# A change to a kernel

A Trainium2 kernel in raw Bass. Each change is traced through the code before it is run; then its result is given, and at the end why.

## The inputs

From the reference program:

~~~python
D_MODEL = 1024
BATCH = 1
SEQ = 256
DEPTH = 2
DEC_BATCH = 8
DEC_SEQ = 8
PAST_LEN = 2048
PAGE_SIZE = 128
N_A_LAYERS = DEPTH // 2
N_B_LAYERS = DEPTH - N_A_LAYERS
FFN_DIM = 2816
GDN_HEADS = 8
GDN_DK = 128
GDN_DV = 128
GDN_QK_DIM = GDN_HEADS * GDN_DK
GDN_V_DIM = GDN_HEADS * GDN_DV
GDN_CONV_DIM = 2 * GDN_QK_DIM + GDN_V_DIM
GDN_IN_DIM = GDN_CONV_DIM + GDN_V_DIM + 2 * GDN_HEADS
CONV_W = 4
GDN_CHUNK = 64
MLA_HEADS = 8
Q_LORA = 512
KV_LORA = 256
NOPE_DIM = 128
ROPE_DIM = 64
V_HEAD_DIM = 128
QK_HEAD_DIM = NOPE_DIM + ROPE_DIM
ROPE_THETA = 10000.0
Q_BLOCK = 128
EPS = 1e-6
kernel_name = "yoco_gdn_mla_macaron_decode_step"
~~~

The reference program's inputs, by name, type and shape:

~~~text
x_prompt: float32 [1, 256, 1024]
x_sample: float32 [8, 8, 1024]
state_gdn: float32 [1, 8, 8, 128, 128]
state_conv: float32 [1, 8, 3, 3072]
cache_ckv: float32 [160, 128, 256]
cache_kpe: float32 [160, 128, 64]
page_table: int32 [8, 16]
norm_pre: float32 [2, 3, 1024]
norm_post: float32 [2, 3, 1024]
ffn_in: float32 [2, 2, 1024, 5632]
ffn_out: float32 [2, 2, 2816, 1024]
gdn_w_in: float32 [1, 1024, 4112]
gdn_conv_w: float32 [1, 4, 3072]
gdn_dt_bias: float32 [1, 8]
gdn_a_log: float32 [1, 8]
gdn_norm: float32 [1, 128]
gdn_w_out: float32 [1, 1024, 1024]
mla_kvin_norm: float32 [1024]
mla_w_dkv: float32 [1024, 320]
mla_kv_norm: float32 [256]
mla_w_uk: float32 [256, 1024]
mla_w_uv: float32 [256, 1024]
mla_w_dq: float32 [1, 1024, 512]
mla_q_norm: float32 [1, 512]
mla_w_uq: float32 [1, 512, 1536]
mla_w_o: float32 [1, 1024, 1024]
~~~

## The kernel

This version passes the check below. Parts that the changes do not touch are left out, as marked.

~~~python
from contextlib import ExitStack
import numpy as np
import concourse.bass as bass
from concourse import mybir
from concourse.alu_op_type import AluOpType as ALU
ACT = mybir.ActivationFunctionType
AX = mybir.AxisListType
F32 = mybir.dt.float32
F32R = mybir.dt.float32r
I32 = mybir.dt.int32
P = 128
D_MODEL, SEQ, DEC_B, DEC_S = 1024, 256, 8, 8
FFN_DIM, HEADS, CONV_W = 2816, 8, 4
PAST, PAGE, KV_LORA, ROPE, NOPE, Q_LORA = 2048, 128, 256, 64, 128, 512
NSMP = DEC_B * DEC_S
TOK = SEQ + NSMP
KT = D_MODEL // P
HT = FFN_DIM // P
CHUNK = 16 * P
EPS = 1e-6
SCALE = (NOPE + ROPE) ** -0.5
NPAGES = DEC_B * (PAST // PAGE)
SEQ_PAGES = PAST // PAGE
# ... lines 24 to 30 left out
BASE, NCHUNK = {}, 0
for _name, _n in PARTS:
    BASE[_name] = NCHUNK
# ... lines 34 to 84 left out
def build(nc, io):
    ctx = ExitStack()
    with ctx:
        def sb(name, shape, dt=F32, where=ctx):
            return where.enter_context(nc.sbuf_tensor(name, shape, dt))
        def sem(name):
            return ctx.enter_context(nc.semaphore(name))
        raw = [sb(f"raw{i}", [P, CHUNK]) for i in range(2)]
# ... lines 93 to 112 left out
        ctok = sb("ctok", [P, 3, KV_LORA])
# ... lines 114 to 140 left out
        ctx.enter_context(nc.sbuf_tensor("arena_end", [P, AW], F32))
        psum = ctx.enter_context(nc.psum_tensor("psum", [P, 8, 512], F32))
        bank = [psum[:, i, :] for i in range(8)]
# ... lines 144 to 148 left out
        hi_ready, lo_ready, chunk_done = sem("hi_ready"), sem("lo_ready"), sem("chunk_done")
# ... lines 150 to 160 left out
        def load_chunk(sp, c0, pair=0):
            c = c0 + 2 * pair
            if c0 >= 2:
                sp.wait_ge(lo_ready, c - 1)
            sp.dma_start(raw[c0 % 2][:, :], io["wts"][bass.ds(c, 1), :, :].rearrange("a p n -> p (a n)")) \
              .then_inc(raw_landed[c0 % 2], 16)
        def split_hi(act, c0, pair=0):
            if isinstance(pair, int) and c0 + 2 * pair >= NCHUNK:
                return
            act.wait_ge(raw_landed[c0 % 2], 16 * (c0 // 2 + 1) + 16 * pair)
            if c0 >= 2:
                act.wait_ge(chunk_done, c0 + 2 * pair - 1)
            act.activation(w_hi[c0 % 2][:, :], raw[c0 % 2][:, :], ACT.Copy).then_inc(hi_ready, 1)
        def split_lo(eng, c0, pair=0):
            if isinstance(pair, int) and c0 + 2 * pair >= NCHUNK:
                return
            eng.wait_ge(hi_ready, c0 + 2 * pair + 1)
            eng.wait_ge(lo_ready, c0 + 2 * pair)
            eng.tensor_tensor(w_lo[c0 % 2][:, :], raw[c0 % 2][:, :], w_hi[c0 % 2][:, :].bitcast(F32),
                              ALU.subtract).then_inc(lo_ready, 1)
# ... lines 181 to 193 left out
        def dense_pair(pe, c0, outs0, outs1, first, stat_q):
            pe.wait_ge(hi_ready, c0 + 1)
            pe.wait_ge(lo_ready, c0 + 1)
            def low(k):
                pe.wait_ge(h_lo_ready, first + k + 1)
                for n, o in enumerate(outs0):
                    last = pe.matmul(o, wtile(w_hi, c0, n * KT + k), h_lo[:, k, :], start=False, stop=(k == KT - 1))
                if k == KT - 1:
                    last.then_inc(chunk_done, 1)
                for n, o in enumerate(outs1):
                    pe.matmul(o, wtile(w_hi, c0 + 1, n * KT + k), h_lo[:, k, :], start=False, stop=False)
# ... lines 205 to 278 left out
        def residual_dve(dve, s, pre=None, q=0, c1=None):
            def scale(m):
# ... lines 281 to 284 left out
            def low(m):
                if pre is not None:
                    low_dve(dve, pre[0], m, pre[1])
# ... lines 288 to 341 left out
        def keep_busy(pe, n, b, width=512):
            src = con[:, COFF["level"]:COFF["level"] + width] if width > P else ones[:, 0:width]
            for _ in range(n):
                pe.matmul(bank[b][:, 0:width], ones[:, :], src, start=True, stop=True)
# ... lines 346 to 611 left out
        def gdn_in_dve(dve):
# ... lines 613 to 647 left out
            def front(i, t, c0, pair=0):
                dve.wait_ge(chunk_done, c0 + 2 * pair + 1)
                for n in range(2):
                    b = bank[2 * (c0 % 2) + n]
                    one = pre[:, bass.ds(t + n, 1), :].rearrange("p a n -> p (a n)")
                    dve.tensor_tensor(one[:, 3:3 + SEQ], b[:, 0:SEQ], r_pre[:, 0:SEQ], ALU.mult).then_inc(pre_ready, 1)
# ... lines 654 to 667 left out
            def silu(i, t):
                for n in range(2):
# ... lines 670 to 672 left out
                    dve.tensor_tensor(one[:, 0:SEQ], arena[:, c:c + SEQ], arena[:, e:e + SEQ], ALU.mult).then_inc(qkv_ready, 1)
# ... lines 674 to 691 left out
            for z in range(5):
                if z < 4:
                    dve.wait_ge(chunk_done, BASE["z"] + z + 1)
# ... lines 695 to 703 left out
        def gdn_in_pool(pool):
# ... lines 705 to 710 left out
            pool.tensor_copy(pack[:, :, 0, :], pre[:, :, SEQ:SEQ + 3]).then_inc(packed, 1)
# ... lines 712 to 716 left out
            pool.dma_start(at(A_PRE, G * DEC_B * P), io["s0"][0]).then_inc(s0_landed, 16)
# ... lines 718 to 740 left out
        def qk_act(act, z):
            if z == 1:
                act.wait_ge(stat_done, STATS["qk"])
                act.activation(q_row, bank[4][0:NQK, 0:TOK], ACT.Ln, bias=epsc[0:NQK, :]).then_inc(ln_done, 1)
                act.wait_ge(ln_done, STATS["qk"])
                act.activation(q_row, q_row, ACT.Exp, scale=-0.5).then_inc(qk_r, 1)
        def qk_dve(dve, z):
# ... lines 748 to 754 left out
            else:
                for t in range(8 * (z - 2), 8 * (z - 2) + 8):
                    dve.wait_ge(factor_wide, t + 1)
                    scale = P ** -0.5 if t < HEADS else 1.0
# ... lines 759 to 761 left out
        def core_pe(pe, g):
# ... lines 763 to 860 left out
            for i in range(G):
# ... lines 862 to 865 left out
                last = pe.matmul(so[:, i, 0, :], VB[2][0:NSMP, i, :], U(QM, i, 2), start=False, stop=False,
                                 skip_group_check=True)
# ... lines 868 to 910 left out
        def core_act(act, g):
            for i in range(G):
                act.wait_ge(gr_done, G * g + i + 1)
                act.activation(EG[:, i, :], bank[i][:, 0:TOK], ACT.Exp).then_inc(eg_ready, 1)
            act.wait_ge(dt_diff, 3 * G * (g + 1))
            act.activation(DT[:, :, 0:SEQ], DT[:, :, 0:SEQ], ACT.Exp).then_inc(dt_exp, 1)
            act.activation(DT[0:NSMP, :, SEQ:TOK], DT[0:NSMP, :, SEQ:TOK], ACT.Exp).then_inc(dt_exp, 1)
# ... lines 918 to 934 left out
            act.activation(NW1, e(0, P), ACT.Copy).then_inc(e_act, 1)
            act.wait_ge(e_pe, NE_PE * g + 3)
            act.activation(NQ(g)[:, :, 0, :], e(2, NSMP), ACT.Copy).then_inc(e_act, 1)
            act.wait_ge(e_pe, NE_PE * g + 4)
            act.activation(S1, e(3, P), ACT.Copy).then_inc(e_act, 1)
# ... lines 940 to 943 left out
            act.activation(o_row, bank[7][0:G, 0:TOK], ACT.Ln, scale=1 / P, bias=epsc[0:G, :]).then_inc(ln_done, 1)
            act.wait_ge(ln_done, STATS[f"o{g}"])
            act.activation(o_row, o_row, ACT.Exp, scale=-0.5).then_inc(o_r, 1)
        def core_dve(dve, g):
# ... lines 948 to 979 left out
            dve.tensor_copy(EGL[:, g, :, :], EG[:, :, SEQ - 1:TOK:DEC_S]).then_inc(pad_ready, 1)
        def core_dve2(dve, g):
# ... lines 982 to 1009 left out
            dve.tensor_copy(y[:, hs, P:SEQ], e(1, P)).then_inc(e_dve, 1)
# ... lines 1011 to 1054 left out
        def core_dve_qg(dve, g):
            dve.wait_ge(eg_ready, G * (g + 1))
            dve.wait_ge(tk_done, 3 * (g + 1))
            for i in range(G):
                dve.tensor_tensor(QG1(g)[:, i, :], qkvz[:, G * g + i, P:SEQ], EG[:, i, P:SEQ], ALU.mult).then_inc(qg_ready, 1)
                dve.tensor_tensor(NQ(g)[:, i, 1, :], qkvz[:, G * g + i, SEQ:TOK], EG[:, i, SEQ:TOK], ALU.mult) \
                   .then_inc(qg_ready, 1)
        def core_pool(pool, g):
# ... lines 1063 to 1079 left out
            for i in range(G):
                pool.tensor_tensor(S0[:, i, :, :], S0[:, i, :, :],
                                   EGL[:, g, i, 1:9].unsqueeze(2).to_broadcast([P, DEC_B, P]), ALU.mult).then_inc(s0_decayed, 1)
# ... lines 1083 to 1085 left out
            pool.dma_start(io["sgs"][g], at(A_PRE, G * DEC_B * P)).then_inc(ss_out, 16)
            if g + 1 < NG:
                pool.wait_ge(ss_out, 16 * (g + 1))
                pool.dma_start(at(A_PRE, G * DEC_B * P), io["s0"][g + 1]).then_inc(s0_landed, 16)
# ... lines 1090 to 1092 left out
        def gout_act(act):
# ... lines 1094 to 1096 left out
            for h in range(HEADS):
                act.activation(h_hi[:, h, :], y[:, h, :], ACT.Copy).then_inc(oh_ready, 1)
# ... lines 1099 to 1123 left out
        def next_high(act, m):
            act.activation(h2_hi[:, m, :], x[:, m, :], ACT.Identity, scale=gpre(3)(m)).then_inc(h_hi_ready, 1)
# ... lines 1126 to 1137 left out
        def kv_dve(dve):
# ... lines 1139 to 1143 left out
            dve.wait_ge(chunk_done, c + 1)
            for ct in range(2):
                dve.tensor_tensor(ckvT[:, ct, :], bank[5 + ct][:, 0:TOK], r_pre[:, :], ALU.mult).then_inc(kv_taken, 1)
            dve.wait_ge(chunk_done, c + 2)
            dve.tensor_tensor(kp_raw, bank[7][0:ROPE, 0:TOK], r_pre[0:ROPE, :], ALU.mult).then_inc(kv_taken, 1)
# ... lines 1149 to 1151 left out
            dve.tensor_tensor(kp_c, kp_raw, cc("cos", TOK, ROPE), ALU.mult).then_inc(kv_step, 1)
# ... lines 1153 to 1158 left out
            dve.tensor_tensor(kp_s, bank[5][0:ROPE, 0:TOK], cc("sin", TOK, ROPE), ALU.mult).then_inc(kv_step, 1)
# ... lines 1160 to 1165 left out
        NP = DEC_B // 2
        QP = 4
        NQT = SEQ_PAGES // QP
        NUN = NP * NQT
        HP = PAGE // 2
        PGW = 2 * P + HP
        UW = QP * 2 * PGW
        CW_ = QP * 2 * 2 * P
        NTS = 3
        qlat = marena[:, 0:16 * TOK].rearrange("p (c h t) -> p c h t", c=2, h=HEADS)
        o_ = 16 * TOK
        uoff = [h_plain[:, 0:UW], h_plain[:, UW:2 * UW], marena[:, o_:o_ + UW]]
        slot = [u.rearrange("p (g s n) -> p g s n", g=QP, s=2) for u in uoff]
        qd = marena[:, o_:o_ + 4 * TOK].rearrange("p (t n) -> p t n", t=4)
        o_ += UW
        plain = marena[:, o_:o_ + CW_].rearrange("p (g s c) -> p g s c", g=QP, s=2)
        o_ += CW_
# ... lines 1183 to 1192 stand in the diff
        pst = ssx
        sn = r_post[:, 0:NP * NSMP]
        oacc = [sqx[p][:, 0:KV_LORA] for p in range(NP)]
        ust = lambda i, j: lnv[:, 8 * i + j:8 * i + j + 1]
        nst = lambda j, p=0, n=1: lnv[:, 128 + 4 * j + p:128 + 4 * j + p + n]
        aland = [sem(f"aland{i}") for i in range(NTS)]
        bland = [sem(f"bland{i}") for i in range(NTS)]
        (dq_taken, dq_sq, dq_sum, dq_n, qn_hi, qn_lo, qp_taken, qp_rot, qp_step, qpe_ready, qnh, qnl, uk_done,
         qlat_ready, ctok_t, ctok_ready) = (sem(n) for n in (
             "dq_taken", "dq_sq", "dq_sum", "dq_n", "qn_hi", "qn_lo", "qp_taken", "qp_rot", "qp_step",
             "qpe_ready", "qnope_hi", "qnope_lo", "uk_done", "qlat_ready", "ctok_t", "ctok_ready"))
        (ps_done, ps_masked, ps_max, ps_exp, ps_norm, pt_done, pt_taken, po_done, po_hi, po_lo) = (sem(n) for n in (
            "ps_done", "ps_masked", "ps_max", "ps_exp", "ps_norm", "pt_done", "pt_taken", "po_done", "po_hi", "po_lo"))
        (q_packed, n_scores, n_stat, n_exp, n_tr, n_trt, n_pv, n_acc) = (sem(n) for n in (
            "q_packed", "new_scores", "new_stat", "new_exp", "new_transposed", "new_t_taken", "new_values",
            "new_acc"))
        (s_done, s_mx, s_exp, s_alpha, s_tr, s_trt, c_tr, c_dve, c_act, pv_page, s_l, s_o, s_nrm, s_ot, s_hi, s_lo) = (
            sem(n) for n in ("scores_done", "unit_max", "numerators", "unit_alpha", "num_transposed", "num_t_taken",
                             "page_transposed", "plain_dve", "plain_act", "values_page", "denominator", "values_merged",
                             "out_normed", "out_transposed", "out_hi", "out_lo"))
        qlat0_ready = sem("qlat0_ready")
        uv_done = sem("uv_done")
        PU = [(h, qt) for h in range(HEADS) for qt in range(2)]
        def mla_q_pe(pe):
# ... lines 1217 to 1233 left out
            dense_in(pe, c, 0, 4, 4, [bank[n][:, 0:TOK] for n in range(4)], q_hi, q_lo).then_inc(chunk_done, 1)
            pe.wait_ge(ctok_ready, 3)
            dense_in(pe, c + 1, 0, 4, 4, [bank[4 + n][:, 0:TOK] for n in range(4)], q_hi, q_lo).then_inc(chunk_done, 1)
            pe.wait_ge(qnl, 4)
            dense_in(pe, c + 2, 0, 4, 4, [bank[n][:, 0:TOK] for n in range(4)], q_hi, q_lo).then_inc(chunk_done, 1)
            c = BASE["uk"]
            pe.wait_ge(hi_ready, c + 1)
            pe.wait_ge(lo_ready, c + 1)
            pe.wait_ge(qnl, 8)
            for h in range(HEADS):
# ... lines 1244 to 1247 left out
                for ct in range(2):
                    b = (2 * h + ct + 4) % 8
                    if h >= 4:
                        pe.wait_ge(qlat_ready, 2 * (h - 4) + 2)
# ... lines 1252 to 1260 left out
            last.then_inc(chunk_done, 1)
        def mla_q_act(act):
            c = BASE["dq"]
            for j in range(2):
                split_hi(act, c + 2 + j)
# ... lines 1266 to 1272 left out
            for t in range(4):
                act.wait_ge(dq_n, t + 1)
                act.activation(ol_hi[:, 8 + t, :], qd[:, t, :], ACT.Copy).then_inc(qn_hi, 1)
            c = BASE["uq"]
            for half_ in range(2):
                act.wait_ge(chunk_done, c + 1 + half_)
                for n in range(4):
                    act.activation(ol_hi[:, 4 * half_ + n, :], bank[4 * half_ + n][:, 0:TOK], ACT.Copy).then_inc(qnh, 1)
                split_hi(act, c + 2 + half_)
            act.wait_ge(chunk_done, c + 3)
            for n in range(4):
                act.activation(y[:, n, :], bank[n][:, 0:TOK], ACT.Copy).then_inc(qp_taken, 1)
            split_hi(act, c + 4)
# ... lines 1286 to 1292 stand in the diff
            for j in range(2):
                dve.wait_ge(chunk_done, c + j + 1)
                for n in range(2):
                    dve.tensor_tensor(qd[:, 2 * j + n, :], bank[2 * j + n][:, 0:TOK], r_pre[:, :], ALU.mult) \
                       .then_inc(dq_taken, 1)
                split_lo(dve, c + 2 + j)
                if j == 0:
                    dve.wait_ge(dq_sq, 2)
# ... lines 1301 to 1306 left out
            dve.tensor_copy(ctok[:, 0:2, :], bank[6][:, :].rearrange("p (u c) -> p u c", u=2)).then_inc(ctok_ready, 2)
            dve.tensor_copy(ctok[0:NSMP, 2, :], bank[7][0:NSMP, 0:KV_LORA]).then_inc(ctok_ready, 1)
# ... lines 1309 to 1317 left out
            for half_ in range(2):
                for n in range(4):
                    h = 4 * half_ + n
                    dve.wait_ge(qnh, h + 1)
                    dve.tensor_tensor(ol_lo[:, h, :], bank[h][:, 0:TOK], ol_hi[:, h, :].bitcast(F32), ALU.subtract) \
                       .then_inc(qnl, 1)
                split_lo(dve, c + 2 + half_)
            for n in range(4):
                dve.wait_ge(qp_taken, n + 1)
                dve.tensor_tensor(y[:, 4 + n, :], y[:, n, :], cc("cos", TOK), ALU.mult).then_inc(qp_step, 1)
            for n in range(4):
# ... lines 1329 to 1335 stand in the diff
                else:
                    dve.wait_ge(chunk_done, BASE["uk"] + 1)
                dve.wait_ge(qlat0_ready, h + 1)
                dve.tensor_copy(qlat[:, 1, h, :], bank[(2 * h + 5) % 8][:, 0:TOK]).then_inc(qlat_ready, 2)
                n, q = h // 2, h % 2
# ... lines 1341 to 1348 stand in the diff
            nk, qs = (qt + 1) * P, slice(qt * P, (qt + 1) * P)
            if n >= 1:
                pe.wait_ge(ps_masked, n + n // 2)
            o = bank[PS_BANK][:, 0:nk]
            pe.matmul(o, qlat[:, 0, h, qs], ckvT[:, 0, 0:nk], start=True, stop=False)
            pe.matmul(o, qlat[:, 1, h, qs], ckvT[:, 1, 0:nk], start=False, stop=False)
            pe.matmul(o, qpe[:, h, qs], kpeT[:, 0:nk], start=False, stop=True).then_inc(ps_done, 1)
        def p_numerators_pe(pe, m):
# ... lines 1357 to 1372 stand in the diff
                    last = pe.matmul(bank[PO_BANK][:, ct * P:(ct + 1) * P], ctok[:, kt, ct * P:(ct + 1) * P],
                                     pt_[m % 2][:, kt, :], start=(kt == 0), stop=(kt == qt))
            last.then_inc(po_done, 1)
        def p_exp_act(act, n):
            nk = (PU[n][1] + 1) * P
            act.wait_ge(ps_max, 2 * n + 2)
            act.activation(ps_[n % 4][:, 0:nk], ps_[n % 4][:, 0:nk], ACT.Exp, scale=SCALE,
                           bias=pst[:, 4 * n + 1:4 * n + 2], accum_out=pst[:, 4 * n + 2:4 * n + 3]).then_inc(ps_exp, 1)
        def p_transposed_act(act, m):
            qt = PU[m][1]
            act.wait_ge(pt_done, m + 1)
            if m >= 2:
                act.wait_ge(po_done, m - 1)
            act.activation(pt_[m % 2][:, 0:qt + 1, :],
                           bank[PP_BANK][:, 0:(qt + 1) * P].rearrange("p (k q) -> p k q", k=qt + 1), ACT.Copy) \
               .then_inc(pt_taken, 1)
        def p_high_act(act, m):
            h, qt = PU[m]
            act.wait_ge(po_done, m + 1)
            act.activation(ol_hi[:, 2 * h:2 * h + 2, qt * P:(qt + 1) * P],
                           bank[PO_BANK][:, 0:2 * P].rearrange("p (c q) -> p c q", c=2), ACT.Copy).then_inc(po_hi, 1)
        def p_mask_dve(dve, n):
            h, qt = PU[n]
            nk = (qt + 1) * P
            dve.wait_ge(ps_done, n + 1)
            if n >= 4:
                dve.wait_ge(pt_done, n - 3)
            dst, src = ps_[n % 4], bank[PS_BANK]
            if qt:
                dve.tensor_copy(dst[:, 0:P], src[:, 0:P]).then_inc(ps_masked, 1)
            dve.tensor_tensor(dst[:, nk - P:nk], src[:, nk - P:nk], cc("causal", P), ALU.add).then_inc(ps_masked, 1)
            dve.wait_ge(ps_masked, n + 1 + (n + 1) // 2)
            dve.tensor_reduce(pst[:, 4 * n:4 * n + 1], dst[:, 0:nk], AX.X, ALU.max).then_inc(ps_max, 1)
            dve.wait_ge(ps_max, 2 * n + 1)
            dve.tensor_scalar(pst[:, 4 * n + 1:4 * n + 2], pst[:, 4 * n:4 * n + 1], -SCALE, None, ALU.mult) \
               .then_inc(ps_max, 1)
        def p_norm_dve(dve, m):
            nk = (PU[m][1] + 1) * P
            dve.wait_ge(ps_exp, m + 1)
            dve.reciprocal(pst[:, 4 * m + 3:4 * m + 4], pst[:, 4 * m + 2:4 * m + 3]).then_inc(ps_norm, 1)
            dve.wait_ge(ps_norm, 2 * m + 1)
            dve.tensor_scalar(ps_[m % 4][:, 0:nk], ps_[m % 4][:, 0:nk], pst[:, 4 * m + 3:4 * m + 4], None, ALU.mult) \
               .then_inc(ps_norm, 1)
        def p_low_dve(dve, m):
            h, qt = PU[m]
            dve.wait_ge(po_hi, m + 1)
            dve.tensor_tensor(ol_lo[:, 2 * h:2 * h + 2, qt * P:(qt + 1) * P],
                              bank[PO_BANK][:, 0:2 * P].rearrange("p (c q) -> p c q", c=2),
                              ol_hi[:, 2 * h:2 * h + 2, qt * P:(qt + 1) * P].bitcast(F32), ALU.subtract).then_inc(po_lo, 1)
        def new_scores_pe(pe):
            pe.wait_ge(q_packed, 4)
            ks = slice(SEQ, TOK)
            for p in range(NP):
                o = bank[V_BANK][:, p * NSMP:(p + 1) * NSMP]
                pe.matmul(o, qpk[:, 0, p, :], ckvT[:, 0, ks], start=True, stop=False)
# ... lines 1428 to 1443 stand in the diff
            act.wait_ge(n_stat, 3)
            for p in range(NP):
                act.activation(sn[:, p * NSMP:(p + 1) * NSMP], sn[:, p * NSMP:(p + 1) * NSMP], ACT.Exp, scale=SCALE,
# ... lines 1447 to 1453 stand in the diff
            dve.wait_ge(n_scores, 1)
            dve.tensor_tensor(sn, bank[V_BANK][:, 0:NP * NSMP], cc("smask", NP * NSMP), ALU.add).then_inc(n_stat, 1)
            dve.wait_ge(n_stat, 1)
            dve.tensor_reduce(nst(0, 0, NP), sn.rearrange("p (b k) -> p b k", b=NP), AX.X, ALU.max).then_inc(n_stat, 1)
            dve.wait_ge(n_stat, 2)
# ... lines 1459 to 1467 stand in the diff
            pe.wait_ge(aland[i % NTS], 16 * QP * (i // NTS + 1))
# ... lines 1469 to 1487 stand in the diff
            for g in range(QP):
                last = pe.transpose(bank[T_BANK][:, g * P:(g + 1) * P], pbuf[i % 2][:, g * P:(g + 1) * P], ident)
            last.then_inc(s_tr, 1)
        def page_plain_pe(pe, i, g):
            if g == 0:
                pe.wait_ge(c_dve, 2 * i) if i else None
                if i and i % NQT == 1 and i > NQT:
                    pe.wait_ge(s_lo, 2 * (i // NQT))
            elif g == 1:
                pe.wait_ge(c_act, 2 * i) if i else None
            elif g == 2:
                pe.wait_ge(c_dve, 2 * i + 1)
            else:
                pe.wait_ge(c_act, 2 * i + 1)
            for s in range(2):
                for w in range(2):
                    o = (2 * s + w) * P
                    last = pe.transpose(bank[C_BANK[g % 2]][:, o:o + P], slot[i % NTS][:, g, s, w * P:(w + 1) * P], ident)
            last.then_inc(c_tr, 1)
        def values_pe(pe, i):
            pe.wait_ge(s_trt, i + 1)
            pe.wait_ge(c_dve, 2 * (i + 1))
            pe.wait_ge(c_act, 2 * (i + 1))
            pe.wait_ge(s_o, i) if i else pe.wait_ge(n_acc, NP)
            for g in range(QP):
                for s in range(2):
                    rows = slice(s * NSMP, (s + 1) * NSMP)
                    last = pe.matmul(bank[V_BANK][rows, 0:KV_LORA], pts[:, g, rows], plain[:, g, s, :],
                                     start=(g == 0), stop=(g == QP - 1))
                last.then_inc(pv_page, 1)
        def outputs_pe(pe, p):
            pe.wait_ge(s_nrm, 2 * (p + 1))
            pe.wait_ge(c_dve, min(2 * NUN, 2 * (NQT * (p + 1) + 1)))
            for ct in range(2):
# ... lines 1522 to 1567 stand in the diff
                if i:
                    act.wait_ge(pv_page, QP * (i - 1) + g + 1)
                act.activation(plain[:, g, :, :], bank[C_BANK[g % 2]][:, :].rearrange("p (s c) -> p s c", s=2), ACT.Copy) \
                   .then_inc(c_act, 1)
            def high(p):
                act.wait_ge(s_ot, p + 1)
# ... lines 1574 to 1599 stand in the diff
        def obank(c):
# ... lines 1601 to 1608 stand in the diff
                dve.wait_ge(s_mx, 3 * i + 2)
                dve.tensor_scalar(ust(i, 2), ust(i, 1), -SCALE, None, ALU.mult).then_inc(s_mx, 1)
            def copy_plain(i, g):
                dve.wait_ge(c_tr, QP * i + g + 1)
                if i:
                    dve.wait_ge(pv_page, QP * (i - 1) + g + 1)
                dve.tensor_copy(plain[:, g, :, :], bank[C_BANK[g % 2]][:, :].rearrange("p (s c) -> p s c", s=2)) \
                   .then_inc(c_dve, 1)
            def merge(i):
                p = i // NQT
                dve.wait_ge(s_alpha, i + 1)
                if i % NQT:
                    dve.wait_ge(s_l, i)
                old = ust(i - 1, 5) if i % NQT else nst(2, p)
                dve.scalar_tensor_tensor(out=ust(i, 5), in0=old, scalar=ust(i, 4), in1=ust(i, 3), op0=ALU.mult, op1=ALU.add) \
                   .then_inc(s_l, 1)
                dve.wait_ge(pv_page, QP * (i + 1))
                dve.wait_ge(s_o, i) if i % NQT else dve.wait_ge(n_acc, NP)
                dve.scalar_tensor_tensor(out=oacc[p], in0=oacc[p], scalar=ust(i, 4), in1=bank[V_BANK][:, 0:KV_LORA],
                                         op0=ALU.mult, op1=ALU.add).then_inc(s_o, 1)
            def norm(p):
                i = NQT * p + NQT - 1
                dve.wait_ge(s_l, i + 1)
                dve.reciprocal(ust(i, 6), ust(i, 5)).then_inc(s_nrm, 1)
                dve.wait_ge(s_nrm, 2 * p + 1)
                dve.wait_ge(s_o, i + 1)
                if p:
                    dve.wait_ge(s_ot, p)
                dve.tensor_scalar(osb, oacc[p], ust(i, 6), None, ALU.mult).then_inc(s_nrm, 1)
            def low(p):
                for c in range(2):
# ... lines 1640 to 1690 stand in the diff
            p, q = i // NQT, i % NQT
            if i >= NTS:
                eng.wait_ge(c_tr, QP * (i - NTS + 1))
            for g in range(QP):
                n = page_of(eng, 2 * p + s, QP * q + g)
                eng.dma_start(slot[i % NTS][:, g, s, :], io["cache_t"][bass.ds(n, 1), :, :].rearrange("a p n -> p (a n)")) \
                   .then_inc(land[i % NTS], 16)
        def uv_pe(pe):
            c = BASE["uv"]
            pe.wait_ge(hi_ready, c + 1)
            pe.wait_ge(lo_ready, c + 1)
            pe.wait_ge(s_lo, 2 * NP)
            pe.wait_ge(po_lo, NU)
            for h in range(HEADS):
# ... lines 1705 to 1710 left out
                last.then_inc(uv_done if h < HEADS - 1 else chunk_done, 1)
        def uv_act(act):
            for h in range(HEADS):
                if h < HEADS - 1:
                    act.wait_ge(uv_done, h + 1)
                else:
                    act.wait_ge(chunk_done, BASE["uv"] + 1)
                act.activation(h_hi[:, h, :], bank[h][:, 0:TOK], ACT.Copy).then_inc(oh_ready, 1)
# ... lines 1719 to 1731 left out
        def out_dve_splits(dve, name):
            for j in range(3):
                split_lo(dve, BASE[name] + 2 + j)
# ... lines 1735 to 1742 left out
        def _(sp):
            sp.dma_start(x[:, :, :], io["x_t"]).then_inc(x_landed, 16)
            sp.dma_start(par[:, :], io["params"]).then_inc(x_landed, 16)
            load_chunk(sp, 0)
            load_chunk(sp, 1)
            sp.dma_start(con[:, :], io["consts"]).then_inc(con_landed, 16)
            sp.dma_start(pages[:, :], io["page_table"]).then_inc(con_landed, 16)
            with sp.Fori(0, (BASE["uk"] - 1) // 2) as j:
                for i in range(2):
                    load_chunk(sp, 2 + i, j)
            sp.wait_ge(con_landed, 32)
            sp.wait_ge(chunk_done, BASE["dq"] + 2)
            load_pages(sp, 0, aland, 0)
            load_pages(sp, 0, aland, 1)
# ... lines 1757 to 1771 stand in the diff
                for i in range(2):
                    load_chunk(sp, c + i, j)
            for m in range(0, KT, 2):
                sp.wait_ge(x_ready, 5 * KT + m + 2)
                sp.dma_start(io["y_t"][:, m:m + 2, :], x[:, m:m + 2, :]).then_inc(out_done, 16)
            sp.wait_ge(out_done, 16 * (KT // 2))
        @block.gpsimd
        def _(pool):
# ... lines 1780 to 1783 left out
            pool.wait_ge(chunk_done, BASE["gates"])
            pool.dma_start(arena[:, A_HIST:A_HIST + 24 * DEC_B * 3], io["hist"]).then_inc(s0_landed, 16)
# ... lines 1786 to 1792 left out
            pool.wait_ge(chunk_done, BASE["dq"] + 2)
# ... lines 1794 to 1919 left out
def pack_weights(i):
# ... lines 1921 to 1940 left out
    uk = i["mla_w_uk"].reshape(2, P, HEADS, NOPE)
# ... lines 1942 to 2001 left out
~~~

## The check

Each version is built for the chip and then run in the instruction-level simulator with its race detector on. The run must end, and the outputs must be finite and agree with the reference within bounds. A version can fail by a data race, a semaphore race, a deadlock, NaN or inf, wrong values, a read of memory that it has not written, or a refusal by the build. The simulator fills memory that was never written with NaN and refuses most reads of bytes that still belong to an earlier tile. The race detector takes semaphore waits and drains, with what follows from them, as order. Queue order serves between TensorE's matmuls and transposes, except in the row-tile case below; on another engine it does not order a compute instruction's write after an earlier compute instruction's read, whatever the distance. It also counts as data races, when nothing orders them, two engines on one PSUM bank and 32-partition quadrant, reads included; two matmuls from different row tiles of one tiling mode into one bank and quadrant; and two Pool instructions in which different Q7 cores both read or both write the same 16 partitions, the cores being counted from each operand's start partition. A wait on an engine's compute instruction covers its earlier compute instructions. Most reads of SBUF or PSUM bytes last written under another tensor's name are refused, padding included.

## Change 1, to the kernel above

~~~diff
--- before.py
+++ after.py
@@ -1183,10 +1183,10 @@
         qpe = marena[0:ROPE, o_:o_ + HEADS * TOK].rearrange("p (h t) -> p h t", h=HEADS)
         assert 2 * UW <= H2 and o_ + HEADS * TOK <= AW - H2 - 2 * 2 * HEADS * TOK
         RQ, RT = (BASE["uk"] + 1) % 2, BASE["uk"] % 2
-        qpk = raw[RQ][:, 0:3 * NP * P].rearrange("p (c b q) -> p c b q", c=3, b=NP)
-        pts = raw[RT][:, 0:QP * P].rearrange("p (g q) -> p g q", g=QP)
-        ptn = raw[RT][0:NSMP, 512:512 + NP * P].rearrange("p (b q) -> p b q", b=NP)
-        osb = raw[RT][:, 1024:1024 + KV_LORA]
+        qpk = raw[RT][:, 0:3 * NP * P].rearrange("p (c b q) -> p c b q", c=3, b=NP)
+        pts = raw[RQ][:, 0:QP * P].rearrange("p (g q) -> p g q", g=QP)
+        ptn = raw[RQ][0:NSMP, 512:512 + NP * P].rearrange("p (b q) -> p b q", b=NP)
+        osb = raw[RQ][:, 1024:1024 + KV_LORA]
         ps_ = [yflat[:, i * 256:(i + 1) * 256] for i in range(4)]
         pt_ = [yflat[:, 1024 + i * 256:1024 + (i + 1) * 256].rearrange("p (k q) -> p k q", k=2) for i in range(2)]
         pbuf = [yflat[:, 1536 + i * 512:1536 + (i + 1) * 512] for i in range(2)]
@@ -1286,7 +1286,6 @@
             for h in range(HEADS):
                 act.wait_ge(uk_done, 2 * h + 1)
                 act.activation(qlat[:, 0, h, :], bank[(2 * h + 4) % 8][:, 0:TOK], ACT.Copy).then_inc(qlat0_ready, 1)
-            split_hi(act, BASE["uk"] + 2)
         def mla_q_dve(dve):
             c = BASE["dq"]
             dve.wait_ge(rpre_ready, 5)
@@ -1329,7 +1328,6 @@
                 dve.wait_ge(qp_rot, n + 1)
                 dve.wait_ge(qp_step, n + 1)
                 dve.tensor_tensor(y[:, n, :], bank[n][:, 0:TOK], cc("sin", TOK), ALU.mult).then_inc(qp_step, 1)
-            split_lo(dve, c + 4)
             for h in range(HEADS):
                 if h < HEADS - 1:
                     dve.wait_ge(uk_done, 2 * h + 2)
@@ -1341,8 +1339,7 @@
                 rows = slice(ROPE * q, ROPE * q + ROPE)
                 dve.wait_ge(qp_step, 4 + n + 1)
                 dve.tensor_tensor(qpe[:, h, :], y[rows, 4 + n, :], y[rows, n, :], ALU.add).then_inc(qpe_ready, 1)
-            split_lo(dve, BASE["uk"] + 2)
-        S_BANK, PS_BANK, PP_BANK, PO_BANK, T_BANK, V_BANK, C_BANK = 0, 1, 2, 3, 4, 5, (6, 7)
+        S_BANK, PS_BANK, PP_BANK, PO_BANK, T_BANK, V_BANK, C_BANK = 0, 2, 3, 3, 4, 5, (6, 7)
         NU = len(PU)
         def p_scores_pe(pe, n):
             h, qt = PU[n]
@@ -1357,16 +1354,14 @@
             h, qt = PU[m]
             pe.wait_ge(ps_norm, 2 * m + 2)
             if m >= 1:
-                pe.wait_ge(pt_taken, m)
+                pe.wait_ge(po_lo, m)
             for kt in range(qt + 1):
                 last = pe.transpose(bank[PP_BANK][:, kt * P:(kt + 1) * P], ps_[m % 4][:, kt * P:(kt + 1) * P], ident)
             last.then_inc(pt_done, 1)
         def p_values_pe(pe, m):
             h, qt = PU[m]
             pe.wait_ge(pt_taken, m + 1)
-            if m >= 1:
-                pe.wait_ge(po_lo, m)
-            else:
+            if m == 0:
                 pe.wait_ge(n_acc, 2)
             for ct in range(2):
                 for kt in range(qt + 1):
@@ -1428,16 +1423,17 @@
                 pe.matmul(o, qpk[:, 1, p, :], ckvT[:, 1, ks], start=False, stop=False)
                 last = pe.matmul(o, qpk[0:ROPE, 2, p, :], kpeT[:, ks], start=False, stop=True)
             last.then_inc(n_scores, 1)
+        def new_bank(p):
+            return bank[PO_BANK if p < 2 else V_BANK][:, (p % 2) * KV_LORA:(p % 2 + 1) * KV_LORA]
         def new_values_pe(pe):
             pe.wait_ge(n_exp, NP)
             for p in range(NP):
                 last = pe.transpose(bank[T_BANK][0:NSMP, p * P:(p + 1) * P], sn[:, p * NSMP:(p + 1) * NSMP], ident)
             last.then_inc(n_tr, 1)
             pe.wait_ge(n_trt, 1)
+            pe.wait_ge(pt_taken, 1)
             for p in range(NP):
-                b = PO_BANK if p < 2 else V_BANK
-                last = pe.matmul(bank[b][:, (p % 2) * KV_LORA:(p % 2 + 1) * KV_LORA], ptn[:, p, :], ctok[0:NSMP, 2, :],
-                                 start=True, stop=True)
+                last = pe.matmul(new_bank(p), ptn[:, p, :], ctok[0:NSMP, 2, :], start=True, stop=True)
                 if p % 2:
                     last.then_inc(n_pv, 1)
         def new_exp_act(act):
@@ -1447,7 +1443,7 @@
                                bias=nst(1, p), accum_out=nst(2, p)).then_inc(n_exp, 1)
         def new_transposed_act(act):
             act.wait_ge(n_tr, 1)
-            act.wait_ge(lo_ready, BASE["uk"] + 3)
+            act.wait_ge(lo_ready, BASE["uk"] + 2)
             act.activation(ptn, bank[T_BANK][0:NSMP, 0:NP * P].rearrange("p (b q) -> p b q", b=NP), ACT.Copy) \
                .then_inc(n_trt, 1)
         def new_mask_dve(dve):
@@ -1459,9 +1455,8 @@
             dve.tensor_scalar(nst(1, 0, NP), nst(0, 0, NP), -SCALE, None, ALU.mult).then_inc(n_stat, 1)
         def new_acc_dve(dve):
             for p in range(NP):
-                b = PO_BANK if p < 2 else V_BANK
                 dve.wait_ge(n_pv, p // 2 + 1)
-                dve.tensor_copy(oacc[p], bank[b][:, (p % 2) * KV_LORA:(p % 2 + 1) * KV_LORA]).then_inc(n_acc, 1)
+                dve.tensor_copy(oacc[p], new_bank(p)).then_inc(n_acc, 1)
         def scores_pe(pe, i):
             p = i // NQT
             t = slot[i % NTS]
@@ -1469,19 +1464,22 @@
             pe.wait_ge(bland[i % NTS], 16 * QP * (i // NTS + 1))
             if i >= 1:
                 pe.wait_ge(s_exp, i)
-            o = [bank[S_BANK][s * NSMP:(s + 1) * NSMP, :].rearrange("p (g n) -> p g n", g=QP) for s in range(2)]
+            else:
+                pe.wait_ge(q_packed, 4)
+            o = [[bank[S_BANK + f][s * NSMP:(s + 1) * NSMP, 0:QP * HP].rearrange("p (g n) -> p g n", g=QP) for f in range(2)]
+                 for s in range(2)]
             for w in range(2):
-                for s in range(2):
-                    pe.matmul(o[s], qpk[:, w, p, s * NSMP:(s + 1) * NSMP], t[:, :, s, w * P:(w + 1) * P],
-                              start=(w == 0), stop=False, skip_group_check=True)
-                if w == 1:
-                    pe.wait_ge(s_done, 2 * i + 1)
-                for s in range(2):
-                    f = (s + w) % 2
-                    rows = slice(f * ROPE, (f + 1) * ROPE)
-                    last = pe.matmul(o[s][:, :, f * HP:(f + 1) * HP], qpk[rows, 2, p, s * NSMP:(s + 1) * NSMP],
-                                     t[rows, :, s, 2 * P:PGW], start=False, stop=(w == 1), skip_group_check=True)
-                last.then_inc(s_done, 1)
+                for f in range(2):
+                    for s in range(2):
+                        pe.matmul(o[s][f], qpk[:, w, p, s * NSMP:(s + 1) * NSMP],
+                                  t[:, :, s, w * P + f * HP:w * P + (f + 1) * HP], start=(w == 0), stop=False)
+            for s, f in ((0, 0), (1, 1), (0, 1), (1, 0)):
+                rows = slice(f * ROPE, (f + 1) * ROPE)
+                last = pe.matmul(o[s][f], qpk[rows, 2, p, s * NSMP:(s + 1) * NSMP], t[rows, :, s, 2 * P:PGW],
+                                 start=False, stop=True)
+            last.then_inc(s_done, 1)
+        def s_banks():
+            return psum[:, S_BANK:S_BANK + 2, 0:QP * HP].rearrange("p f (g n) -> p f g n", g=QP)
         def numerators_pe(pe, i):
             pe.wait_ge(s_exp, i + 1)
             pe.wait_ge(s_trt, i) if i else pe.wait_ge(n_trt, 1)
@@ -1522,46 +1520,50 @@
                 last = pe.transpose(bank[C_BANK[0]][:, ct * P:(ct + 1) * P], osb[:, ct * P:(ct + 1) * P], ident)
             last.then_inc(s_ot, 1)
         def attention_pe(pe):
+            pe.wait_ge(qlat_ready, 2 * 5)
+            keep_busy(pe, 2, 4)
             pe.wait_ge(qlat_ready, 2 * HEADS)
             pe.wait_ge(qpe_ready, HEADS)
-            for n in range(NUN + 2):
+            p_scores_pe(pe, 0)
+            for n in range(NUN):
+                scores_pe(pe, n)
                 if n == 0:
-                    p_scores_pe(pe, 0)
                     new_scores_pe(pe)
-                if n < NUN:
-                    scores_pe(pe, n)
-                if 1 <= n <= NUN:
+                else:
                     numerators_pe(pe, n - 1)
-                if n < NUN:
-                    page_plain_pe(pe, n, 0)
-                    page_plain_pe(pe, n, 1)
-                if 1 <= n <= NUN:
+                page_plain_pe(pe, n, 0)
+                page_plain_pe(pe, n, 1)
+                if n < NU - 1:
+                    p_numerators_pe(pe, n)
+                if n > 0:
                     values_pe(pe, n - 1)
-                if 1 <= n < NU:
-                    p_scores_pe(pe, n)
-                if n < NUN:
-                    page_plain_pe(pe, n, 2)
-                    page_plain_pe(pe, n, 3)
-                if 1 <= n <= NU:
-                    p_numerators_pe(pe, n - 1)
-                if n >= 2:
-                    p_values_pe(pe, n - 2)
+                page_plain_pe(pe, n, 2)
+                page_plain_pe(pe, n, 3)
                 if n == 0:
                     new_values_pe(pe)
-                if n and n % NQT == 0 and n <= NUN:
+                if n < NU - 1:
+                    p_values_pe(pe, n)
+                    p_scores_pe(pe, n + 1)
+                if n > 0 and n % NQT == 0:
                     outputs_pe(pe, n // NQT - 1)
+            numerators_pe(pe, NUN - 1)
+            p_numerators_pe(pe, NU - 1)
+            values_pe(pe, NUN - 1)
+            p_values_pe(pe, NU - 1)
+            outputs_pe(pe, NP - 1)
         def attention_act(act):
             def numerators(i):
                 act.wait_ge(s_mx, 3 * (i + 1))
                 if i >= 2:
                     act.wait_ge(s_tr, i - 1)
-                act.activation(pbuf[i % 2], bank[S_BANK][:, :], ACT.Exp, scale=SCALE, bias=ust(i, 2), accum_out=ust(i, 3)) \
+                act.activation(pbuf[i % 2].rearrange("p (g f n) -> p f g n", g=QP, f=2), s_banks(), ACT.Exp, scale=SCALE,
+                               bias=ust(i, 2), accum_out=ust(i, 3)) \
                    .then_inc(s_exp, 1)
                 old = ust(i - 1, 1) if i % NQT else nst(0, i // NQT)
                 act.activation(ust(i, 4), old, ACT.Exp, scale=SCALE, bias=ust(i, 2)).then_inc(s_alpha, 1)
             def transposed(i):
                 act.wait_ge(s_tr, i + 1)
-                act.wait_ge(pv_page, QP * i) if i else act.wait_ge(lo_ready, BASE["uk"] + 3)
+                act.wait_ge(pv_page, QP * i) if i else act.wait_ge(lo_ready, BASE["uk"] + 2)
                 act.activation(pts, bank[T_BANK][:, :].rearrange("p (g q) -> p g q", g=QP), ACT.Copy).then_inc(s_trt, 1)
             def copy_plain(i, g):
                 act.wait_ge(c_tr, QP * i + g + 1)
@@ -1574,26 +1576,31 @@
                 for c in range(2):
                     act.activation(olv(ol_hi, p, c), obank(c), ACT.Copy).then_inc(s_hi, 1)
             pack_act(act)
-            for n in range(NUN + 2):
+            for n in range(NUN):
+                if n < NU - 1:
+                    p_exp_act(act, n)
                 if n == 0:
                     new_exp_act(act)
-                if 1 <= n <= NUN:
+                else:
                     transposed(n - 1)
-                if n < NUN:
-                    numerators(n)
-                    copy_plain(n, 1)
-                if n < NU:
-                    p_exp_act(act, n)
-                if n < NUN:
-                    copy_plain(n, 3)
-                if 1 <= n <= NU:
-                    p_transposed_act(act, n - 1)
-                if n >= 2:
-                    p_high_act(act, n - 2)
+                numerators(n)
+                if n < NU - 1:
+                    p_transposed_act(act, n)
+                copy_plain(n, 1)
+                copy_plain(n, 3)
                 if n == 0:
                     new_transposed_act(act)
-                if n and n % NQT == 0 and n <= NUN:
+                if n < NU - 1:
+                    p_high_act(act, n)
+                else:
+                    p_exp_act(act, n)
+                if n > 0 and n % NQT == 0:
                     high(n // NQT - 1)
+            transposed(NUN - 1)
+            p_transposed_act(act, NU - 1)
+            p_high_act(act, NU - 1)
+            high(NP - 1)
+            split_hi(act, BASE["uk"] + 2)
         def olv(a, p, c):
             t0 = SEQ + 2 * DEC_S * p
             return a[:, c:2 * HEADS:2, t0:t0 + 2 * DEC_S].rearrange("p h (s t) -> p s h t", s=2)
@@ -1601,8 +1608,8 @@
             return bank[C_BANK[0]][:, c * P:(c + 1) * P].rearrange("p (s h t) -> p s h t", s=2, h=HEADS)
         def attention_dve(dve):
             def row_max(i):
-                dve.wait_ge(s_done, 2 * (i + 1))
-                dve.tensor_reduce(ust(i, 0), bank[S_BANK][:, :], AX.X, ALU.max).then_inc(s_mx, 1)
+                dve.wait_ge(s_done, i + 1)
+                dve.tensor_reduce(ust(i, 0), psum[:, S_BANK:S_BANK + 2, 0:QP * HP], AX.XY, ALU.max).then_inc(s_mx, 1)
                 dve.wait_ge(s_mx, 3 * i + 1)
                 old = ust(i - 1, 1) if i % NQT else nst(0, i // NQT)
                 dve.tensor_tensor(ust(i, 1), ust(i, 0), old, ALU.max).then_inc(s_mx, 1)
@@ -1640,51 +1647,53 @@
                     dve.wait_ge(s_hi, 2 * p + 2)
                     dve.tensor_tensor(olv(ol_lo, p, c), obank(c), olv(ol_hi, p, c).bitcast(F32), ALU.subtract).then_inc(s_lo, 1)
             pack_dve(dve)
-            dve.wait_ge(qpe_ready, HEADS)
-            for n in range(NUN + 3):
+            split_lo(dve, BASE["uk"] + 1)
+            for n in range(NUN):
+                p_mask_dve(dve, n)
+                if n < NU - 1:
+                    p_norm_dve(dve, n)
                 if n == 0:
-                    p_mask_dve(dve, 0)
                     new_mask_dve(dve)
-                if n < NUN:
-                    row_max(n)
-                if n == 0:
-                    p_norm_dve(dve, 0)
-                if n >= 3:
-                    p_low_dve(dve, n - 3)
-                if n < NUN:
-                    copy_plain(n, 0)
-                if 1 <= n <= NUN:
+                row_max(n)
+                copy_plain(n, 0)
+                if n > 0:
                     merge(n - 1)
                     if n % NQT == 0:
                         norm(n // NQT - 1)
-                if 1 <= n < NU:
-                    p_mask_dve(dve, n)
-                if n < NUN:
-                    copy_plain(n, 2)
-                if 1 <= n < NU:
-                    p_norm_dve(dve, n)
+                copy_plain(n, 2)
                 if n == 0:
                     new_acc_dve(dve)
-                if n and n % NQT == 0 and n <= NUN:
+                if n < NU - 1:
+                    p_low_dve(dve, n)
+                else:
+                    p_norm_dve(dve, n)
+                if n > 0 and n % NQT == 0:
                     low(n // NQT - 1)
+            merge(NUN - 1)
+            norm(NP - 1)
+            p_low_dve(dve, NU - 1)
+            low(NP - 1)
+            split_lo(dve, BASE["uk"] + 2)
         def qpk_dst(c):
             return qpk[:, c, :, :].rearrange("p b (s h t) -> p (b s) h t", s=2, h=HEADS)
         def qlat_smp(c):
             return qlat[:, c, :, SEQ:TOK].rearrange("p h (b t) -> p b h t", b=DEC_B)
+        def qpe_smp():
+            return qpe[:, :, SEQ:TOK].rearrange("p h (b t) -> p b h t", b=DEC_B)
         def pack_pool(pool):
-            pool.wait_ge(lo_ready, BASE["uk"] + 2)
-            pool.wait_ge(qlat_ready, 2 * HEADS)
+            pool.wait_ge(lo_ready, BASE["uk"] + 1)
+            pool.wait_ge(chunk_done, BASE["uk"] + 1)
+            pool.wait_ge(qlat0_ready, HEADS)
             pool.tensor_copy(qpk_dst(0), qlat_smp(0)).then_inc(q_packed, 1)
         def pack_dve(dve):
-            dve.wait_ge(lo_ready, BASE["uk"] + 2)
             dve.wait_ge(qlat_ready, 2 * HEADS)
             dve.tensor_copy(qpk_dst(1), qlat_smp(1)).then_inc(q_packed, 1)
+            dve.wait_ge(qpe_ready, HEADS)
+            dve.tensor_copy(qpk_dst(2)[0:ROPE], qpe_smp()).then_inc(q_packed, 1)
         def pack_act(act):
-            act.wait_ge(lo_ready, BASE["uk"] + 2)
+            act.wait_ge(lo_ready, BASE["uk"] + 1)
             act.wait_ge(qpe_ready, HEADS)
-            act.activation(qpk_dst(2)[0:ROPE], qpe[:, :, SEQ:TOK].rearrange("p h (b t) -> p b h t", b=DEC_B), ACT.Copy)                .then_inc(q_packed, 1)
-            act.activation(qpk_dst(2)[ROPE:P], qpe[:, :, SEQ:TOK].rearrange("p h (b t) -> p b h t", b=DEC_B), ACT.Copy) \
-               .then_inc(q_packed, 1)
+            act.activation(qpk_dst(2)[ROPE:P], qpe_smp(), ACT.Copy).then_inc(q_packed, 1)
         def page_of(eng, b, n):
             return eng.value_load(pages[0:1, SEQ_PAGES * b + n:SEQ_PAGES * b + n + 1], min_val=0, max_val=io["n_phys"] - 1)
         def load_pages(eng, s, land, i):
@@ -1757,15 +1766,14 @@
             load_chunk(sp, BASE["uk"] + 1)
             sp.wait_ge(qn_hi, 4)
             sp.wait_ge(qn_lo, 4)
-            load_pages(sp, 0, aland, 2)
-            load_chunk(sp, BASE["uk"] + 2)
-            for i in range(NTS, NUN):
+            for i in range(2, NUN):
                 load_pages(sp, 0, aland, i)
             sp.wait_ge(n_scores, 1)
-            sp.wait_ge(s_done, 2 * NUN)
-            load_chunk(sp, BASE["uk"] + 3)
+            sp.wait_ge(s_done, NUN)
+            load_chunk(sp, BASE["uk"] + 2)
             sp.wait_ge(pv_page, QP * NUN)
             sp.wait_ge(s_ot, NP)
+            load_chunk(sp, BASE["uk"] + 3)
             load_chunk(sp, BASE["uk"] + 4)
             c = BASE["uk"] + 5
             with sp.Fori(0, (NCHUNK - c) // 2) as j:
~~~

### Trace

1. Hunks in order.
 - `qpk` moves from `raw[RQ]` to `raw[RT]`; `pts`, `ptn`, `osb` move from `raw[RT]` to `raw[RQ]`.
 - `split_hi(uk+2)`, `split_lo(uk+1)` (written `c + 4`) and `split_lo(uk+2)` leave the query phase.
 - `PS_BANK` becomes 2; `PP_BANK` and `PO_BANK` share bank 3; `S_BANK` 0 now extends over banks 0 and 1.
 - The prefill waits become `po_lo` before the transposes, and `new_values_pe` gains `pt_taken`.
 - `lo_ready` thresholds for `ptn` and `pts` drop to uk+2.
 - `scores_pe` is rewritten with one `s_done` per unit; exp and max read two banks; `AX.XY` is new.
 - The three attention loops are reordered with tails; `keep_busy(pe, 2, 4)` is added.
 - The pack functions change engines and waits; the sync loads of chunks uk+2 and uk+3 move.

2. Chunk numbering. `dense_in` consumes c, c+1, c+2 of uq, and `uk` follows, so uk = uq+3 and `c + 4` is uk+1, the uv chunk. `split_lo(dve, c + 2 + half_)` at half 1 still makes the low part of uk, so PE's `lo_ready, c + 1` for uk is met without the moved calls. `split_hi(act, c + 4)` stays in `mla_q_act`, so hi_ready reaches uk+2 before attention, and the moved `split_lo(uk+1)` can run after `pack_dve`.

3. Is `raw[RT]` free when `qpk` is written? Its readers were the hi and lo splits of uk. Pool and ScalarE wait `lo_ready >= uk+1`; the low split itself waited on the high one. `pack_dve` lost its lo_ready wait, and queue order does not cover VectorE's write after its own read. It waits `qlat_ready >= 16`, raised by VectorE copies issued after `split_lo(uk)`, and a wait on an engine's compute instruction covers its earlier compute instructions. Closed.

4. Who writes `qpk`? Pool writes part 0 after `qlat0_ready >= 8`, VectorE part 1 after qlat_ready 16, VectorE part 2 on partitions 0-63 after `qpe_ready >= 8`, ScalarE part 2 on 64-127. That is 1+2+1 = 4, and `scores_pe(0)` waits `q_packed, 4` before any read. Shapes are [.,8,8,8] on both sides. Regions are disjoint.

5. Is `raw[RQ]` free for `pts` and `ptn`? Both first writes wait `lo_ready >= uk+2`, met by the `split_lo(uk+1)` that VectorE issues before its loop. `osb` is first written by `norm(0)`, after VectorE waited on `pv_page`, whose matmuls waited on `s_trt`, whose copy waited on that lo_ready. Ordered.

6. Reloads. Chunk uk+2 lands in `raw[RT]` after `n_scores` and `s_done >= 16`, the last readers of `qpk`. Chunk uk+3 lands in `raw[RQ]` after all `pv_page` and `s_ot >= 4`, the last readers of `pts` and `osb`. `ptn` was read earlier on PE. Chunk uk+4 needs lo_ready uk+3, given by the trailing `split_lo(uk+2)`, whose data was already requested. No cycle.

7. Entry to attention. uk uses bank (2h+ct+4)%8. Bank 4 is last used at h=4, ct=0 and read by ScalarE. VectorE's fifth copy waited `qlat0_ready >= 5`, so `qlat_ready, 10` covers that read before `keep_busy` writes bank 4. Banks 0-3 are last read at h=6 and h=7; qlat_ready 16 covers them, ScalarE's reads included.

8. Scores and row tiles. For f = 0, 1 the full-height matmuls write bank f, partitions of s, columns 0:256; `start` at w=0 clears bank f in two quadrants, separate for each s. The 64-row matmuls take row tile f into bank f only: (0,0) bank 0, (1,1) bank 1, (0,1) bank 1, (1,0) bank 0. Could two row tiles meet in one bank and quadrant, now that the mid-unit `s_done` wait is gone? No: row tile 64 reaches only bank 1, row tile 0 only bank 0. The PSUM rules of the Trainium skill scope a clear to bank and quadrants written, so no (s, f) group clears another. Does dropping `skip_group_check` matter? Each group now starts and stops over one same region, and `values_pe` interleaves the same two row halves unskipped.

9. Order of keys. Bank f, (g, n) holds key f*64+n of page g. The exp writes `pbuf` as "p (g f n) -> p f g n", restoring g*128 + f*64 + n. Input and output are both [128,2,4,64]. The Trainium skill says one instruction can read multiple PSUM banks. `row_max` reduces [128,2,256] to one column with `AX.XY`; the existing reduction from [P,4,64] to [P,4] shows reduced axes are dropped. The max covers exactly the 512 scores. Whether the builder takes a [P,1] output for XY is not printed, but the element count agrees. The new `s_done, i + 1` matches one increment per unit; the next unit waits `s_exp`, which follows `row_max`.

10. Bank 3 shared. m=0: the transpose, ScalarE's copy (`pt_taken` 1), then new values 0 and 1 after `pt_taken, 1`; VectorE copies them (`n_acc` 2); `p_values_pe(0)` waits that. For m>=1, the transposes wait `po_lo, m`, which follows `po_hi`, so both readers are done; the values wait `pt_taken, m+1`. `pt_[m % 2]` reuse keeps `po_done, m - 1`. Every hand-over is closed.

11. Loop n=0. PE: p_scores 0, scores 0, new_scores, plain 0 and 1, p_numerators 0 (ps_norm 2), plain 2 (c_dve 1), plain 3 (c_act 1), new values, p_values 0, p_scores 1 (ps_masked 1). VectorE: mask, norm (ps_exp 1), new mask, row_max, copies, new_acc, p_low. ScalarE: p_exp, new_exp, numerators, p_transposed, plain 1 and 3, new_transposed, p_high. ScalarE reaches p_transposed once row_max 0 and new mask are done, neither of which needs it. No cycle.

12. n=1: plain(1,0) needs c_dve 2, already given. p_numerators 1 needs ps_norm 4 and po_lo 1. values 0 needs s_trt 1, issued by ScalarE ahead of its numerators. `copy_plain(1,0)` needs pv_page 1, which comes before PE's plain 2. p_scores 2 waits ps_masked 3 = 1+2. Works.

13. n=4: `outputs_pe(0)` waits s_nrm 2 and c_dve 10; VectorE has issued `copy_plain(4,2)`, the tenth, and `norm(0)` by then. p_scores 5 waits ps_masked 7, the total of units 0-4. `plain(5,0)` waits `s_lo, 2` before bank 6 is rewritten.

14. n=15 and tails. p_scores 15 is issued at n=14. ScalarE issues p_exp 15 after its plain copies, VectorE p_norm 15 after its own. PE's tail needs, among others, s_exp 16, ps_norm 32, po_lo 15, s_trt 16, pt_taken 16, s_nrm 8, c_dve 32; the other engines' loops and tails give them in matching order. All 16 prefill units get each stage once, and s_ot reaches 4. uv then sees po_lo 16 and s_lo 8.

15. `ps_` reuse: `p_mask_dve(n)` still waits `pt_done, n-3`. First writes into `y` follow the `qpe_ready` wait in `pack_dve`, or semaphores that follow it. Pool's lines around `pack_pool` are left out; its new waits (lo_ready uk+1, chunk_done uk+1, qlat0_ready 8) are all met before attention.

16. No fault was found. The riskiest new access is the row-tiled score write into banks 0 and 1 without the old wait, closed by `o[s][f]` with rows of the same f. The remaining doubt is builder acceptance of `AX.XY` and the unseen Pool lines. The forecast is a pass.

Verdict before the run: it passes the check (chance of passing: 84 in 100).

### Result

The version passed the check.

## Why change 1 passed

A near version failed with a data race:

~~~text
RaceCondition: Single-core race (core 0)
READ(raw1) without proper synchronization with prior op WRITE(raw1) which is Pool instruction #173, but this READ is only synchronized with Pool instructions through #160.
Prior Instruction I-1428 :  PL TensorCopy wait:S[qlat0_ready]>=8 out=[dt.float32@raw1_set:[[2048, 128], [1, 512]]] in=[dt.float32@marena_set+256:[[12312, 128], [8, 8], [320, 8], [1, 8]]]  update:S[q_packed]++1
[cut]
~~~

From that version to this one:

~~~diff
--- before.py
+++ after.py
@@ -1465,4 +1465,6 @@
             if i >= 1:
                 pe.wait_ge(s_exp, i)
+            else:
+                pe.wait_ge(q_packed, 4)
             o = [[bank[S_BANK + f][s * NSMP:(s + 1) * NSMP, 0:QP * HP].rearrange("p (g n) -> p g n", g=QP) for f in range(2)]
                  for s in range(2)]
~~~

The easiest break is the first read of `qpk`. Before the change, PE ran `new_scores_pe`, with its `pe.wait_ge(q_packed, 4)`, before `scores_pe(pe, 0)`. The reordered loop calls `scores_pe(pe, n)` first, so that wait comes too late for unit 0. `p_scores_pe(pe, 0)` does not help: it reads `qlat` and `qpe`, and the earlier waits on `qlat_ready` and `qpe_ready` order nothing after Pool's copy.

The added `else: pe.wait_ge(q_packed, 4)` restores the order: 1 increment from Pool, 2 from VectorE and 1 from ScalarE. Later units follow unit 0.

The near version differs only by lacking that wait. Its message names the write: Pool's TensorCopy I-1428, waiting on `qlat0_ready` 8, writing 512 contiguous elements in each partition of `raw1` and raising `q_packed`. That is `qpk_dst(0)`, 4 × 128 elements, in `raw[RT]`. The cut message does not name the reader; it is likely the first w=0 matmul of `scores_pe(pe, 0)`, synchronised with Pool only through #160. The deciding rule, from the check and the message, is that another engine's read needs a semaphore wait after the write. The Bass rules likewise require cross-engine waits for data dependencies.

On a chip. No chip run of this version is shown, and a pass in the simulator leaves that open.

The trace in hindsight. The forecast was right. Step 4 decided it: it listed the writers of `qpk`, summed the increments to 4 and quoted the `q_packed, 4` wait in `scores_pe(0)`, exactly the line the near version lacked. Step 16 ranked the row-tiled score writes as the riskiest access; the near version failed elsewhere, though step 4 had already closed that place. The result settles the doubt about builder acceptance of `AX.XY` in steps 9 and 16, and bears out step 8 on the group check. Steps 15 and 16 rested partly on left-out Pool lines.

To carry over. When a loop is reordered so that a consumer moves ahead of the call holding the wait for its shared operand, check that the consumer now waits itself for every engine that writes the operand.
